# A change to a kernel

A Trainium2 kernel in raw Bass. Each change is traced through the code before it is run; then its result is given, and at the end why.

## The inputs

From the reference program:

~~~python
D_MODEL = 1024
BATCH = 1
SEQ = 512
DEPTH = 1
CHUNK = 64
A_HEADS = D_MODEL // 128
A_HEAD_DIM = 64
A_LEFT_CHUNKS = 8
A_BAND = A_LEFT_CHUNKS + 1
A_MAX_REL = 128
B_HEADS = D_MODEL // 128
B_Q_LORA = D_MODEL // 4
B_KV_LORA = D_MODEL // 8
B_NOPE = 64
B_ROPE = 32
B_V_DIM = 64
B_QK_DIM = B_NOPE + B_ROPE
ROPE_THETA = 10000.0
Q_BLOCK = 128
A_WIDTH = A_HEADS * A_HEAD_DIM
B_WIDTH = B_HEADS * B_V_DIM
D_MIX = A_WIDTH + B_WIDTH
IN_COLS = 3 * A_WIDTH + B_Q_LORA + B_KV_LORA + B_ROPE
D_FF = ((8 * D_MODEL // 3 + 127) // 128) * 128
EPS = 1e-6
NEG_INF = -1e30
CONV_WIDTH = D_MODEL // 2
RWKV_WIDTH = D_MODEL - CONV_WIDTH
RWKV_HEAD = 64
RWKV_HEADS = RWKV_WIDTH // RWKV_HEAD
CONV_K = 31
DECAY_LORA = 64
A_LORA = 64
GATE_LORA = 160
D_FF_2 = 2816
FFN_CONV_K = 3
N_RWKV_IN = 3 * RWKV_WIDTH + DECAY_LORA + A_LORA + GATE_LORA
N_IN = 2 * CONV_WIDTH + N_RWKV_IN
RMS_EPS = 1e-6
LN_EPS = 1e-5
LNX_EPS = 64e-5
_drawn_inputs = setup_inputs
def setup_inputs(seed=0):
    out = dict(first_inputs(seed))
    for name, value in second_inputs(seed + 1).items():
        if name != "x":
            out[name + "_2"] = value
    return out
def setup_inputs(seed=0):
    import zlib
    import numpy as np
    out = dict(_drawn_inputs(seed))
    spreads = {}
    factors = {'mix_norm': 4.59,
     'a_q_norm': 8.0,
     'a_k_norm': 8.0,
     'b_q_lat_norm': 8.0,
     'b_kv_lat_norm': 7.97,
     'b_q_nope_norm': 8.0,
     'b_q_rope_norm': 8.0,
     'b_k_nope_norm': 8.0,
     'b_k_rope_norm': 8.0,
     'ffn2_norm': 2.696,
     'mix_pre_g_2': 2.737,
     'mix_post_g_2': 3.769,
     'conv_dw_b_2': 7.093,
     'conv_ln_g_2': 15.96,
     'conv_ln_b_2': 37.096,
     'w2_2': 5.873,
     'k_k_2': 39.82,
     'k_a_2': 3.992,
     'lnx_g_2': 18.68,
     'lnx_b_2': 50.85,
     'ffn_pre_g_2': 2.869,
     'ffn_post_g_2': 4.144,
     'ffn_dw_b_2': 7.506}
    for name, (base, spread) in spreads.items():
        noise = np.random.default_rng([zlib.crc32(name.encode()), seed]).standard_normal(out[name].shape)
        drawn = base * np.exp(spread * noise) if base else spread * noise
        out[name] = __import__('jax').numpy.asarray(drawn.astype(out[name].dtype))
    for name, factor in factors.items():
        out[name] = (out[name] * factor).astype(out[name].dtype)
    return out
~~~

## The kernel

This version passes the check below. Parts that the changes do not touch are left out, as marked.

~~~python
from contextlib import ExitStack
import numpy as np
import concourse.bass as bass
from concourse import mybir
P = 128
T = 512
NT = T // P
D = 1024
KD = D // P
DFF = 2816
KF = DFF // P
CH = 64
NC = T // CH
RING = 4
SLAB = KD * P
DOWN_CUT = [(0, 8), (8, 16), (16, 22)]
CONV_K = 31
# ... lines 18 to 25 left out
SLABS = [("gu1", 2 * KF), ("down1", 24), ("in1", 16), ("uq", 2), ("ukv", 1), ("out1", 8),
         ("gu2", 2 * KF), ("down2", 24), ("in2", 23), ("out2", 8), ("up", 2 * KF), ("down3", 24)]
def starts(items):
    at, n = {}, 0
    for name, count in items:
        at[name] = n
        n += count
    return at, n
SLAB_AT, N_SLABS = starts(SLABS)
N_LOADS = -(-N_SLABS // RING) * RING
VEC_COLS = [("ffn1_norm", 8), ("mix_norm", 8), ("a_q_norm", 1), ("a_k_norm", 1), ("b_q_lat_norm", 2),
            ("b_kv_lat_norm", 1), ("b_q_nope_norm", 1), ("b_q_rope_norm", 1), ("b_k_nope_norm", 1),
            ("b_k_rope_norm", 1), ("ffn2_norm", 8), ("final_norm", 8), ("ada_b", 48),
# ... lines 39 to 43 left out
BOTH_COLS = [("ident", 128), ("head2", 2), ("ones", 1)]
BLOCK1_COLS = [("head4", 4), ("quarter", 1), ("swap", 128)]
BLOCK2_COLS = [("eye64", 64), ("su", 64), ("iu", 64), ("niu", 64), ("np0", 64), ("nq0", 64),
               ("off32", 64), ("off64", 64), ("center", 128), ("block", 128), ("mean512", 128), ("keep", 512)]
BOTH_AT, N_BOTH = starts(BOTH_COLS)
# ... lines 49 to 55 stand in the diff
RK_STEPS = ["tv", "tk tb tq", "ar+p0", "mr+mt", "q0", "q1 p1", "x", "p2+r1", "q2", "r2 q3", "r3", "rt1", "y1", "r4",
            "rt2", "y2", "r5", "w+z", "g+rho", "hd", "y", "d"]
def recurrence_plan():
    plan, made, unit = {}, 0, 0
    first = RK_STEPS.index("q0") + 1
    order = [(0, step) for step in RK_STEPS[:-1]] + [(1, step) for step in RK_STEPS[:first]] + [(0, RK_STEPS[-1])] + \
        [(1, step) for step in RK_STEPS[first:]]
    for half, step in order:
        for g in range(2):
            for item in step.split():
                parts = item.split("+")
# ... lines 67 to 102 left out
def build(nc, x_in, slabs, ada_in, vec_in, both_in, block1_in, block2_in, rope_in, relb_in, lora_in, g2b_in,
          y_out):
    ctx = ExitStack()
    with ctx:
# ... lines 107 to 127 left out
        mod_t, small_t = place("mod", 48 + 32), place("small", 256)
# ... lines 129 to 132 left out
        xT, h_hi, h_lo = tiles(xT_t, KD), tiles(hi_t, KD), tiles(lo_t, KD)
        w_raw, w_hi, w_lo = (tiles(t, RING, SLAB) for t in (wraw_t, whi_t, wlo_t))
        tmp = tiles(tmp_t, 6)
        act_hi, act_lo = tiles(acth_t, KF), tiles(actl_t, KF)
        def slot(name, at, n, dt=F32, w=T):
# ... lines 138 to 173 left out
        mid_a = slot("mid_a", 0, KD)
        mid_h = tiles(place("mid_h", KD * T, offset=h_at), KD)
        bank_pair = [ctx.enter_context(nc.psum_tensor(f"banks{i}", [P, 2 * T], F32)) for i in range(4)]
        bank = [bank_pair[i // 2][:, T * (i % 2):T * (i % 2) + T] for i in range(8)]
        def vec(k, j=0, n=1):
            return vec_t[:, VEC_AT[k] + j:VEC_AT[k] + j + n]
        def const(k):
            for t, at, cols in ((both_t, BOTH_AT, BOTH_COLS), (block1_t, BLOCK1_AT, BLOCK1_COLS),
                                (block2_t, BLOCK2_AT, BLOCK2_COLS)):
                if k in at:
                    return t[:, at[k]:at[k] + dict(cols)[k]]
# ... lines 185 to 189 left out
        n_std, n_rs = small_t[:, 0:4], small_t[:, 4:8]
        both_ms, both_std, both_rs2, both_rs = (small_t[:, 8 + 4 * i:12 + 4 * i] for i in range(4))
# ... lines 192 to 198 left out
        def S(name):
            if name not in sems:
                sems[name] = ctx.enter_context(nc.semaphore(name))
            return sems[name]
# ... lines 203 to 265 left out
        def _(sp):
            for dst, src in ((both_t, both_in), (vec_t, vec_in)):
                sp.dma_start(dst[:, :], src).then_inc(S("tables_in"), 16)
            for h in range(2):
                sp.dma_start(xT[:, 4 * h:4 * h + 4, :], x_in[:, 4 * h:4 * h + 4, :]).then_inc(S(f"x_in{h}"), 16)
                for r in (2 * h, 2 * h + 1):
                    sp.dma_start(w_raw[:, r, :], slabs[r]).then_inc(S(f"w_raw_in{r}"), 16)
            sp.dma_start(block1_t[:, :], block1_in).then_inc(S("block1_in"), 16)
            reordered, after = SLAB_AT["in2"] // RING, -(-SLAB_AT["out2"] // RING)
            with sp.Fori(1, reordered) as i:
                for r in range(RING):
                    sp.wait_ge(S("slab_done"), i * RING + (r + 1 - RING))
                    sp.dma_start(w_raw[:, r, :], slabs[i * RING + r]).then_inc(S(f"w_raw_in{r}"), 16)
            for n in range(reordered * RING, after * RING):
                sp.wait_ge(S("slab_done"), n + 1 - RING)
                sp.dma_start(w_raw[:, n % RING, :], slabs[slab_source(n)]).then_inc(S(f"w_raw_in{n % RING}"), 16)
            with sp.Fori(after, N_LOADS // RING) as i:
                for r in range(RING):
# ... lines 284 to 290 stand in the diff
        def _(pool):
            def split(n, r, loads):
                pool.wait_ge(S(f"w_raw_in{r}"), loads)
                pool.nop(nofuse=True)
                nc.gpsimd.tensor_scalar(w_hi[:, r, :], w_raw[:, r, :], 1.0, 1.0, ALU.mult, ALU.mult).then_inc(S("w_hi"), 1)
                pool.wait_ge(S("w_hi"), n + 1)
                nc.gpsimd.tensor_tensor(w_lo[:, r, :], w_raw[:, r, :], w_hi[:, r, :], ALU.subtract).then_inc(S("w_split"), 1)
            def normalise(t):
                _, _, L = pair_step(t)
                pool.wait_ge(S("row_recip"), t + 1)
# ... lines 301 to 308 stand in the diff
                    split(i * RING + r, r, i * 16 + 16)
            for n in range(before * RING, SLAB_AT["out1"] + 3):
                split(n, n % RING, 16 * (n // RING + 1))
            nc.gpsimd.memset(maskb[:, 0, :], 0.0).then_inc(S("mask_made"), 1)
            pool.wait_ge(S("mask_made"), 1)
            nc.gpsimd.memset(maskb[0:CH, 0, T - CH:T], -1e30).then_inc(S("mask_made"), 1)
            for t in range(8 * NT):
# ... lines 316 to 324 stand in the diff
            def passes(out, hi, lo, rhs_hi, rhs_lo, start, stop):
                mm(out, hi, rhs_hi, start=start, stop=False, skip_group_check=True)
                mm(out, hi, rhs_lo, start=False, stop=False, skip_group_check=True)
                return mm(out, lo, rhs_hi, start=False, stop=stop, skip_group_check=True)
            def product(out, n, r, act_h, act_l, ks=range(KD), first=0, start=True, stop=True, wait_k=None, at_slab=0):
                pe.wait_ge(S("w_split"), n + 1)
                for i, k in enumerate(ks):
                    if wait_k is not None:
                        wait_k(k)
                    w = slice(P * (at_slab + i), P * (at_slab + i) + P)
                    hi, lo = w_hi[:, r, w], w_lo[:, r, w]
                    a, b = start and i == 0, stop and i == len(ks) - 1
                    last = passes(out, hi, lo, act_h[:, first + k, :], act_l[:, first + k, :], a, b)
# ... lines 338 to 344 stand in the diff
                            wait_bank(n)
                            pe.wait_ge(S("w_split"), at + n + 1)
                        if n == 0:
                            wait_k(k)
                        w, r = slice(P * k, P * k + P), (at + n) % RING
# ... lines 350 to 357 stand in the diff
                mm(out, act_h[:, k, tok], w_lo[:, r, w], start=False, stop=False, skip_group_check=True)
                return mm(out, act_l[:, k, tok], w_hi[:, r, w], start=False, stop=stop, skip_group_check=True)
            def stat(out, square, mask, start, width):
                for t in range(NT):
                    last = mm(out[:, width * t:width * t + width], square[:, P * t:P * t + P], mask,
                              start=start and t == 0, stop=True, skip_group_check=True)
                return last
# ... lines 365 to 375 left out
            def norm_stats(name):
                if name == "ffnpre":
                    for j in range(KD):
                        pe.wait_ge(S("pre_square"), j + 1)
# ... lines 380 to 389 stand in the diff
                pe.wait_ge(S("gained_square"), 8)
                stat(bank[4], tmp[:, 3, :], const("ones"), False, 1).then_inc(S("gained_stat"), 1)
            def norm_spread(name):
                q = NORMS.index(name)
# ... lines 394 to 410 stand in the diff
            def down(name, o, done, done_at, norm):
                at = SLAB_AT[name]
                for m in range(KD):
                    if m >= 4:
                        pe.wait_ge(S(done), done_at + m - 3)
                    elif name == "down3":
# ... lines 417 to 424 left out
                if norm in LATE:
                    return
                norm_stats(norm)
                if norm == "mixpre":
                    gained_stats()
                    pe.wait_ge(S("both_rs"), 1)
                    spread(bank[6], both_rs, 1).then_inc(S("both_spread"), 1)
                    pe.wait_ge(S("norm_rs"), NORMS.index(norm) + 1)
                    spread(bank[5], n_rs, 1).then_inc(S("norm_spread"), 1)
                else:
                    norm_spread(norm)
            pe.wait_ge(S("tables_in"), 32)
# ... lines 437 to 459 left out
            for m in range(16):
                if m == 0:
                    first_two(at, after_norm("mix"), lambda n: pe.wait_ge(S("x_new"), 5 + n), "mix")
                elif 2 <= m < 12:
                    if m >= 4:
                        pe.wait_ge(S("in1_raw"), m - 3)
                    product(bank[m % 4], at + m, (at + m) % RING, h_hi, h_lo).then_inc(S("slab_done"), 1)
                elif m >= 12:
                    pe.wait_ge(S("w_split"), at + m + 1)
# ... lines 469 to 486 left out
            for t in range(14):
# ... lines 488 to 494 left out
                if t in (0, 3, 6):
                    pe.wait_ge(S("w_split"), n + 1)
# ... lines 497 to 611 left out
            def project(m):
                before = m - 4
# ... lines 614 to 621 left out
            def free_banks(name, g, half):
                _, b, _, parts = RK_PLAN[half, name, g]
                for bk in range(b, b + parts):
                    if bk in last_use:
                        before, value = last_use[bk]
# ... lines 627 to 709 left out
            def recurrence(half):
# ... lines 711 to 791 left out
                for c in range(1, NC - 1):
                    for g in range(2):
# ... lines 794 to 802 left out
                        src = mHD if c == 1 else mS
# ... lines 804 to 842 left out
            def conv_stats():
                for j in range(4):
                    pe.wait_ge(S("conv_square"), j + 1)
                    stat(bank[7], conv_square[j], const("ones"), j == 0, 1).then_inc(S("conv_stat"), 1)
            def conv_spread():
                pe.wait_ge(S("conv_rs"), 1)
                pe.wait_ge(S("conv_d"), 4)
                spread(bank[6], n_rs, 1).then_inc(S("conv_spread"), 1)
            first_two(at, after_norm("mixpre"), lambda n: pe.wait_ge(S("x_new"), 21 + n))
# ... lines 852 to 876 left out
            for m in range(4, KD):
                pe.wait_ge(S("mid_a"), m - 3)
                product(bank[m % 4], at + m, (at + m) % RING, h_hi, h_lo).then_inc(S("slab_done"), 1)
            norm_stats("mixpost")
            norm_spread("mixpost")
            norm_stats("ffnpre")
            norm_spread("ffnpre")
            at = SLAB_AT["up"]
            def up_pair(i, u):
                for m in range(2):
                    n = 2 * u + m
                    pe.wait_ge(S("taps"), i * 4 + (n + 1))
                    product(bank[n], i * 4 + (at + n), (at + n) % RING, h_hi, h_lo).then_inc(S("slab_done"), 1)
            first_two(at, after_norm("ffnpre"), lambda n: pe.wait_ge(S("taps"), n + 1))
            up_pair(0, 1)
            with pe.Fori(1, KF // 2) as i:
                up_pair(i, 0)
                up_pair(i, 1)
            down("down3", 2 * KF, "mid_h", 0, "ffnpost")
        @block.scalar
        def _(act):
            f = nc.scalar.activation
            def norm_squares(name, src, wait=None):
                if name == "ffnpre":
                    for j in range(KD):
                        wait(j)
                        if j >= 4:
                            act.wait_ge(S("pre_stat"), j - 3)
                        f(tmp[:, j % 4, :], src[:, j, :], ACT.Square).then_inc(S("pre_square"), 1)
                    act.wait_ge(S("pre_stat"), 8)
# ... lines 907 to 917 stand in the diff
                    if name == "mixpre":
                        if j >= 3:
# ... lines 920 to 939 stand in the diff
                        f(h_hi[:, j, :], tmp[:, 4 + j % 2, :], ACT.Copy).then_inc(S("norm_hi"), 1)
            def gate_up(name, o):
                with act.Fori(0, KF // 2) as i:
# ... lines 943 to 947 left out
            norm_squares("ffn1", xT, lambda j: act.wait_ge(S(f"x_in{j // 4}"), 16) if j % 4 == 0 else None)
# ... lines 949 to 954 left out
            norm_squares("mix", xT, lambda j: act.wait_ge(S("x_new"), j + 1))
            act.wait_ge(S("slab_done"), SLAB_AT["in1"])
# ... lines 957 to 962 left out
            for i, name in enumerate(IN1_RAW + LATENT_RAW):
# ... lines 964 to 967 left out
                if i == 3:
                    act.wait_ge(S("hd_stat"), 4)
                    f(hd_rs["lat"][:, 0:4], bank[7][:, 0:4], ACT.Sqrt, bias=EPS, scale=1.0 / 256).then_inc(S("hd_std"), 1)
                    f(hd_rs["lat"][:, 4:8], bank[7][:, 4:8], ACT.Sqrt, bias=EPS, scale=1.0 / 128).then_inc(S("hd_std"), 1)
                    f(hd_rs["lat"][:, 8:12], bank[7][:, 8:12], ACT.Sqrt, bias=EPS, scale=1.0 / 32).then_inc(S("hd_std"), 1)
                if i == 11:
                    act.wait_ge(S("hd_stat"), 12)
                    f(hd_rs["main"], bank[5][:, 0:64], ACT.Sqrt, bias=EPS, scale=1.0 / 64).then_inc(S("hd_std"), 1)
                if i == 21:
                    act.wait_ge(S("hd_stat"), 22)
                    up = hd_rs["up"]
                    f(up[:, 0:32], bank[7][:, 0:32], ACT.Sqrt, bias=EPS, scale=1.0 / 64).then_inc(S("hd_std"), 1)
                    f(up[:, 32:64], bank[7][:, 32:64], ACT.Sqrt, bias=EPS, scale=1.0 / 32).then_inc(S("hd_std"), 1)
                    f(up[:, 64:96], bank[7][:, 64:96], ACT.Sqrt, bias=EPS, scale=1.0 / 64).then_inc(S("hd_std"), 1)
                    act.dma_start(rope, rope_in).then_inc(S("rope_in"), 16)
            def softmax(t):
                _, _, L = pair_step(t)
# ... lines 985 to 991 left out
            def keep_turned(t):
                _, _, L = pair_step(t)
                for e in range(2) if t < late_steps else range(1):
# ... lines 995 to 997 left out
                    f(probT[t % 2][:, e, 0:L], bank[4 + e][:, 0:L], ACT.Copy).then_inc(S(f"probT{e}"), 1)
            def out_hi(p):
                act.wait_ge(S("values"), NT * p + NT)
                f(h_hi[:, p, :], bank[values_bank(p)][:, :], ACT.Copy).then_inc(S("o_hi"), 1)
# ... lines 1002 to 1013 left out
            norm_squares("ffn2", xT, lambda j: act.wait_ge(S("x_new"), 8 + j + 1))
            act.wait_ge(S("slab_done"), SLAB_AT["gu2"])
# ... lines 1016 to 1021 left out
            norm_squares("mixpre", xT, lambda j: act.wait_ge(S("x_new"), 16 + j + 1))
# ... lines 1023 to 1025 left out
            def raw_in(m):
                n, r = slab_of_shift(m), shift_rows(m)
                act.wait_ge(S("slab_done"), SLAB_AT["in2"] + n + 1)
                if m == 0:
                    act.wait_ge(S("keep_mu"), 1)
                f(shift_tile(m), bank[n % 4][r, :], ACT.Copy, scale=keep_mu[r, mu_of(m):mu_of(m) + 1]).then_inc(S("in2_raw"), 1)
            def gate_in(j):
                act.wait_ge(S("slab_done"), SLAB_AT["in2"] + conv_slab(j) + 2)
# ... lines 1034 to 1036 left out
            def move(name, dst, g, half, scale=1.0):
                act.wait_ge(S("rk_mm"), RK_PLAN[half, name, g][0])
                f(rows(dst, g), made_at(half, name, g), ACT.Copy, scale=scale).then_inc(S("rk_" + name), 1)
            def inverse_root(first, eps, scale, done):
                for g in range(2):
                    f(bank[6 + g][:, :], bank[6 + g][:, :], ACT.Ln, bias=eps, scale=scale).then_inc(S("rk_ln"), 1)
# ... lines 1043 to 1062 left out
            def decays(half, g):
# ... lines 1064 to 1066 left out
                f(upto, cum, ACT.Exp, scale=-DECAY).then_inc(S("rk_exp"), 1)
                f(inverse, cum, ACT.Exp, scale=DECAY).then_inc(S("rk_exp"), 1)
                f(before, without, ACT.Exp, scale=-DECAY).then_inc(S("rk_exp"), 1)
            def recurrence(half):
# ... lines 1071 to 1105 left out
                else:
# ... lines 1107 to 1110 left out
                    f(n_std, bank[7][:, 0:4], ACT.Sqrt, bias=1e-5, scale=1.0 / 512).then_inc(S("conv_std"), 1)
                    for j in range(4):
                        act.wait_ge(S("conv_t"), j + 1)
                        f(conv_out[:, j, :], conv_out[:, j, :], ACT.Silu, bias=vec("conv_ln_b", j)).then_inc(S("conv_silu"), 1)
# ... lines 1115 to 1154 left out
            recurrence(0)
            values_turned(1)
            recurrence(1)
# ... lines 1158 to 1164 stand in the diff
                    act.wait_ge(S("up_product"), i * 2 + (u + 1))
                    for m in range(2):
                        n = 2 * u + m
                        act.wait_ge(S("slab_done"), i * 4 + (SLAB_AT["up"] + n + 1))
                        w2 = vec_t[:, bass.ds(i * 12 + (VEC_AT["ffn_dw_w"] + 3 * n + 2), 1)]
                        b = vec_t[:, bass.ds(i * 4 + (VEC_AT["ffn_dw_b"] + n), 1)]
                        f(tmp[:, n, :], bank[n][:, :], ACT.Identity, bias=b, scale=w2).then_inc(S("tap2"), 1)
                    act.wait_ge(S("taps"), i * 4 + (4 + 2 * u + 1))
                    f(tmp[:, 2 * u, :], tmp[:, 2 * u, :], ACT.Silu).then_inc(S("up_silu"), 1)
            norm_squares("ffnpost", mid_h, lambda j: act.wait_ge(S("mid_h"), j + 1))
        @block.vector
        def _(dve):
            v = nc.vector
            step = [0]
            def link(ins):
                step[0] += 1
                ins.then_inc(S("vector_step"), 1)
                dve.wait_ge(S("vector_step"), step[0])
            def sum_squares(name, j):
                if not 1 <= j <= 6:
                    return
                q = SUMMED.index(name)
                dve.wait_ge(S("norm_square"), 8 * q + j + 1)
                if 6 * q + j > 1:
                    dve.wait_ge(S("norm_acc"), 6 * q + j - 1)
                v.tensor_tensor(tmp[:, 4, :], tmp[:, 4, :], tmp[:, j % 2, :], ALU.add).then_inc(S("norm_acc"), 1)
                if name == "mixpre":
# ... lines 1192 to 1194 left out
                    v.tensor_tensor(tmp[:, 5, :], tmp[:, 5, :], tmp[:, 2 + j % 2, :], ALU.add).then_inc(S("gained_acc"), 1)
            def norm_rs(name):
                q = NORMS.index(name)
                dve.wait_ge(S("norm_std"), q + 1)
# ... lines 1199 to 1229 stand in the diff
                    dve.wait_ge(S("norm_hi"), 8 * HI_AT[name] + j + 1)
                    t = tmp[:, 4 + j % 2, :]
                    if name in shf:
                        v.scalar_tensor_tensor(out=h_lo[:, j, :], in0=t, scalar=shf[name][:, j:j + 1], in1=h_hi[:, j, :],
                                               op0=ALU.add, op1=ALU.subtract).then_inc(S("norm_lo"), 1)
                    else:
                        v.tensor_tensor(h_lo[:, j, :], t, h_hi[:, j, :], ALU.subtract).then_inc(S("norm_lo"), 1)
# ... lines 1237 to 1243 stand in the diff
                lo(KD - 1)
            def norm_add(name, src):
                norm_rs(name)
# ... lines 1247 to 1254 stand in the diff
                dve.wait_ge(S(product), i * 2 + ((o if product == "ff_product" else 0) + u + 3))
                hi = acth_t[:, bass.ds(at * T, T)]
                v.tensor_copy(hi, t).then_inc(S("act_hi"), 1)
                dve.wait_ge(S("act_hi"), i * 2 + (o + u + 1))
                v.tensor_tensor(actl_t[:, bass.ds(at * T, T)], t, hi, ALU.subtract).then_inc(S("act_lo"), 1)
            def gate_up(name, o):
                at = SLAB_AT[name]
                with dve.Fori(0, KF // 2) as i:
# ... lines 1263 to 1274 left out
            def modulation(a, loads, u):
                dve.wait_ge(S(f"ada_in{u}"), loads)
                v.tensor_tensor_reduce(out=adaw[:, u, :], in0=adaw[:, u, :], in1=silc, scale=1.0, scalar=0.0,
                                       op0=ALU.mult, op1=ALU.add, accum_out=mod_sum).then_inc(S("ada_row"), 1)
# ... lines 1279 to 1281 left out
            def gains_made():
                link(v.tensor_tensor(mod, mod, vec("ada_b", 0, 48), ALU.add))
                link(v.scalar_tensor_tensor(out=gs["mixpre"], in0=mod[:, 8:16], scalar=1.0, in1=vec("mix_pre_g", 0, 8),
                                            op0=ALU.add, op1=ALU.mult))
                v.tensor_tensor(gs["mixpre"], gs["mixpre"], vec("final_norm", 0, 8), ALU.mult)
                v.scalar_tensor_tensor(out=gs["ffnpre"], in0=mod[:, 32:40], scalar=1.0, in1=vec("ffn_pre_g", 0, 8),
                                       op0=ALU.add, op1=ALU.mult)
                v.tensor_tensor(gp["mixpost"], mod[:, 16:24], vec("mix_post_g", 0, 8), ALU.mult)
                v.tensor_tensor(gp["ffnpost"], mod[:, 40:48], vec("ffn_post_g", 0, 8), ALU.mult)
            def add_half(o, at, n_slabs, scale, norm):
                for m in range(KD):
                    sum_squares(norm, m - 1)
                    dve.wait_ge(S("slab_done"), at + n_slabs * (m + 1))
# ... lines 1295 to 1302 stand in the diff
                    dve.wait_ge(S(name), _ + 1)
            dve.wait_ge(S("tables_in"), 32)
# ... lines 1305 to 1319 stand in the diff
            def apply(dst, gain, scale=None):
                r = applied[0]
                dve.wait_ge(S("hd_spread"), r + 1)
                ins = v.scalar_tensor_tensor(out=dst, in0=dst, scalar=gain, in1=bank[spread_bank(r)],
# ... lines 1324 to 1326 left out
            def split_latent(src, hi, lo):
                link(v.tensor_copy(hi, src))
                v.tensor_tensor(lo, src, hi, ALU.subtract).then_inc(S("cq_split"), 1)
            dest = [cq[:, 0, :], cq[:, 1, :], ckv[:, 0, :], kr[:, 0, :]] + [qa[:, j, :] for j in range(4)] + \
                   [ka[:, j, :] for j in range(4)] + [va[:, t, :] for t in range(NT)]
            link(v.tensor_scalar(gain_q[:, 0:1], vec("a_q_norm"), 64.0 ** -0.5, None, ALU.mult))
            link(v.tensor_scalar(gain_q[:, 1:2], vec("b_q_nope_norm"), 96.0 ** -0.5, None, ALU.mult))
            link(v.tensor_scalar(gain_q[:, 2:3], vec("b_q_rope_norm"), 96.0 ** -0.5, None, ALU.mult))
            for m in range(16):
                if m == 12:
                    dve.wait_ge(S("hd_std"), 4)
                    v.reciprocal(hd_rs["main"], hd_rs["main"]).then_inc(S("hd_rs"), 1)
                    for j in range(4):
                        apply(qa[:, j, :], gain_q[:, 0:1]).then_inc(S("hd_applied"), 1)
                    for j in range(2):
                        apply(ka[:, j, :], vec("a_k_norm")).then_inc(S("hd_applied"), 1)
                dve.wait_ge(S("slab_done"), SLAB_AT["in1"] + (m + 1 if m < 12 else 16))
                if m < 12:
                    v.tensor_tensor(dest[m], bank[m % 4], rs_copy, ALU.mult).then_inc(S("in1_raw"), 1)
                else:
                    v.tensor_scalar(dest[m], bank[m % 4], n_rs[:, m - 12:m - 11], None, ALU.mult).then_inc(S("in1_raw"), 1)
                if m == 5:
                    dve.wait_ge(S("hd_std"), 3)
                    v.reciprocal(hd_rs["lat"], hd_rs["lat"]).then_inc(S("hd_rs"), 1)
                if m == 6:
# ... lines 1352 to 1354 left out
                    apply(cq[:, 1, :], vec("b_q_lat_norm", 1)).then_inc(S("hd_applied"), 1)
# ... lines 1356 to 1358 left out
                    apply(ckv[:, 0, :], vec("b_kv_lat_norm")).then_inc(S("hd_applied"), 1)
                    dve.wait_ge(S("hd_applied"), 2)
                    split_latent(ckv[:, 0, :], ckv_hi[:, 0, :], ckv_lo[:, 0, :])
                if m == 8:
                    apply(kr[:, 0, :], vec("b_k_rope_norm")).then_inc(S("hd_applied"), 1)
# ... lines 1364 to 1366 left out
            for t in range(14):
                if t in (2, 5, 13):
                    dve.wait_ge(S("slab_done"), SLAB_AT["uq"] + (2, 5, 13).index(t) + 1)
# ... lines 1370 to 1373 left out
                if 1 <= t < 3:
                    apply(ka[:, t + 1, :], vec("a_k_norm")).then_inc(S("hd_applied"), 1)
            dve.wait_ge(S("hd_std"), 7)
            v.reciprocal(hd_rs["up"], hd_rs["up"]).then_inc(S("hd_rs"), 1)
            def late_norm(j):
                if j < 10:
                    if j < 4:
                        dst, gain = qn[:, j, :], gain_q[:, 1:2]
                    elif j < 6:
                        dst, gain = qr[:, j - 4, :], gain_q[:, 2:3]
                    else:
                        dst, gain = kn[:, j - 6, :], vec("b_k_nope_norm")
                    apply(dst, gain).then_inc(S("hd_applied"), 1)
# ... lines 1387 to 1394 left out
                v.tensor_tensor(m, m, tmp[:, 4, :], ALU.add).then_inc(S("roped"), 1)
                dve.wait_ge(S("roped"), k + 1)
            def score_max(t):
                p, _, L = pair_step(t)
                for e in range(2):
# ... lines 1400 to 1407 left out
                    added = relb[:, b, T - L:T] if p < 4 else maskb[:, 0, T - L:T]
                    last = v.tensor_tensor_reduce(out=prob[:, 2 * (t % 4) + e, 0:L], in0=bank[2 * (t % 2) + e][:, 0:L],
                                                  in1=added, scale=1.0, scalar=LOWEST, op0=ALU.add, op1=ALU.max,
                                                  accum_out=of_step(row_max, t)[:, e:e + 1])
                link(last)
                v.tensor_scalar(of_step(row_nmax, t), of_step(row_max, t), -1.0, None, ALU.mult).then_inc(S("row_nmax"), 1)
            def row_recip(t):
                dve.wait_ge(S("probs"), 2 * t + 2)
                v.reciprocal(of_step(row_sum, t), of_step(row_sum, t)).then_inc(S("row_recip"), 1)
            def keep_turned(t):
                _, _, L = pair_step(t)
# ... lines 1419 to 1422 left out
            def out_lo(p):
                dve.wait_ge(S("o_hi"), p + 1)
                v.tensor_tensor(h_lo[:, p, :], bank[values_bank(p)][:, :], h_hi[:, p, :], ALU.subtract).then_inc(S("o_lo"), 1)
            for i in range(8 * NT + 4):
# ... lines 1427 to 1432 left out
                if 1 <= i <= 8 * NT:
                    row_recip(i - 1)
                if 1 <= i <= 13:
# ... lines 1436 to 1444 stand in the diff
                modulation(a, 16 * (a // 2 + 1), a % 2)
            gains_made()
            add_half(16, SLAB_AT["down2"], 3, 0.5, "mixpre")
            dve.wait_ge(S("block1_in"), 32)
            norm_split("mixpre", gs["mixpre"])
            v.tensor_scalar(keep_mu, vec("mu", 0, 15), -1.0, 1.0, ALU.mult, ALU.add).then_inc(S("keep_mu"), 1)
            link(v.tensor_scalar(omka, vec("k_a", 0, 4), -1.0, 1.0, ALU.mult, ALU.add))
            def shifted(m):
                r, dst = shift_rows(m), shift_tile(m)
                dve.wait_ge(S("in2_raw"), m + 1)
                v.scalar_tensor_tensor(out=dst[:, 1:T], in0=bank[slab_of_shift(m) % 4][r, 0:T - 1], scalar=vec("mu", mu_of(m))[r, :],
                                       in1=dst[:, 1:T], op0=ALU.mult, op1=ALU.add).then_inc(S("in2_shifted"), 1)
# ... lines 1457 to 1459 left out
            def masked(dst, src, mask, g):
                return v.tensor_tensor(rows(dst, g), src, every_chunk(const(mask)), ALU.mult)
            def keys(half, g):
# ... lines 1463 to 1465 left out
                v.tensor_scalar(keys_of[half][g], rk_k[:, 2 * half + g, :], vec("k_k", 2 * half + g), None, ALU.mult)\
                    .then_inc(S("rk_kk"), 1)
            def prepare(half, g):
# ... lines 1469 to 1475 left out
                v.tensor_tensor(without, cum, rk_w[half][:, g, :], ALU.subtract).then_inc(S("rk_cum"), 1)
# ... lines 1477 to 1494 left out
            def convolve(n):
                for k, j in taps[done[0]:done[0] + n]:
                    w, out, before = vec("conv_w", CONV_K * j + k), tap_sum(k, j), tap_sum(k - 1, j)
                    if k == 0:
# ... lines 1499 to 1501 left out
                        v.tensor_scalar(out, tap_source(k, j), w, vec("conv_b", j), ALU.mult, ALU.add).then_inc(S("conv"), 1)
# ... lines 1503 to 1509 left out
            def factors(half, g):
# ... lines 1511 to 1513 left out
                upto, inverse, before = decay_of[half][g]
# ... lines 1515 to 1521 left out
                v.tensor_tensor(w_, kn_, before, ALU.mult).then_inc(S("rk_factors"), 1)
            def recurrence(half):
# ... lines 1524 to 1540 left out
                for g in range(2):
                    dve.wait_ge(S("rk_p0"), n0 + g + 1)
                    v.tensor_tensor(rows(mR, g), rows(mP, g), every_chunk(const("eye64")), ALU.add).then_inc(S("rk_r0"), 1)
# ... lines 1544 to 1595 left out
                if half:
                    dve.wait_ge(S("conv_std"), 1)
                    v.reciprocal(n_rs, n_std).then_inc(S("conv_rs"), 1)
# ... lines 1599 to 1604 left out
                for c in range(1, NC - 1):
                    for g in range(2):
                        dve.wait_ge(S(f"rk_step{g}"), (NC - 2) * half + c)
                        dve.wait_ge(S("rk_hd"), n0 + g + 1)
                        v.scalar_tensor_tensor(out=mS[:, g, CH * (c + 1):CH * (c + 2)], in0=bank[6 + g][:, CH * c:CH * c + CH],
                                               scalar=d_end[half][:, 8 * g + c:8 * g + c + 1], in1=mHD[:, g, CH * c:CH * c + CH],
                                               op0=ALU.mult, op1=ALU.add).then_inc(S(f"rk_state{g}"), 1)
# ... lines 1612 to 1621 left out
            def final_norm(j):
                if j == 0:
                    dve.wait_ge(S("norm_spread"), NORMS.index("mixpre") + 1)
# ... lines 1625 to 1652 left out
            def mix_split(j):
                src = conv_out[:, j, :] if j < 4 else rk_r[:, j - 4, :]
                link(v.tensor_copy(h_hi[:, j, :], src))
                v.tensor_tensor(h_lo[:, j, :], src, h_hi[:, j, :], ALU.subtract).then_inc(S("mix_split"), 1)
# ... lines 1657 to 1663 left out
            out(1)
            dve.wait_ge(S("rk_out"), 4)
            for j in range(4, 8):
# ... lines 1667 to 1674 stand in the diff
            with dve.Fori(0, KF // 2) as i:
                for u in range(2):
                    for m in range(2):
# ... lines 1678 to 1680 left out
                        v.scalar_tensor_tensor(out=tmp[:, n, 1:T], in0=bank[n][:, 0:T - 1], scalar=w[1], in1=tmp[:, n, 1:T],
                                               op0=ALU.mult, op1=ALU.add).then_inc(S("tap1"), 1)
                        dve.wait_ge(S("tap1"), i * 4 + (n + 1))
                        v.scalar_tensor_tensor(out=tmp[:, n, 2:T], in0=bank[n][:, 0:T - 2], scalar=w[0], in1=tmp[:, n, 2:T],
                                               op0=ALU.mult, op1=ALU.add).then_inc(S("taps"), 1)
                    dve.wait_ge(S("up_silu"), i * 2 + (u + 1))
                    dve.wait_ge(S("taps"), i * 4 + (4 + 2 * u + 2))
                    dve.wait_ge(S("act_lo"), i * 2 + (2 * KF + u + 1))
                    v.tensor_tensor(tmp[:, 4 + u, :], tmp[:, 2 * u, :], tmp[:, 2 * u + 1, :], ALU.mult).then_inc(S("up_product"), 1)
# ... lines 1690 to 1697 stand in the diff
def _slabs(w, order=None):
    k, m = w.shape[0] // P, w.shape[1] // P
    return w.reshape(k, P, m, P).transpose(2, 1, 0, 3).reshape(m, P, k * P)
def _layout(inp):
# ... lines 1702 to 1738 left out
    pair = lambda v, n: _columns(np.tile(v, n), 1)
# ... lines 1740 to 1779 left out
~~~

## The check

Each version is built for the chip and then run in the instruction-level simulator with its race detector on. The run must end, and the outputs must be finite and agree with the reference within bounds. A version can fail by a data race, a semaphore race, a deadlock, NaN or inf, wrong values, a read of memory that it has not written, or a refusal by the build. The simulator fills memory that was never written with NaN and refuses most reads of bytes that still belong to an earlier tile. The race detector takes semaphore waits and drains, with what follows from them, as order. Queue order serves between TensorE's matmuls and transposes, except in the row-tile case below; on another engine it does not order a compute instruction's write after an earlier compute instruction's read, whatever the distance. It also counts as data races, when nothing orders them, two engines on one PSUM bank and 32-partition quadrant, reads included; two matmuls from different row tiles of one tiling mode into one bank and quadrant; and two Pool instructions in which different Q7 cores both read or both write the same 16 partitions, the cores being counted from each operand's start partition. A wait on an engine's compute instruction covers its earlier compute instructions. Most reads of SBUF or PSUM bytes last written under another tensor's name are refused, padding included.

## Change 1, to the kernel above

~~~diff
--- before.py
+++ after.py
@@ -49,7 +49,7 @@
 BLOCK1_AT, N_BLOCK1 = starts(BLOCK1_COLS)
 BLOCK2_AT, N_BLOCK2 = starts(BLOCK2_COLS)
 HI_AT = {"ffn1": 0, "mix": 1, "ffn2": 2, "mixpre": 3, "ffnpre": 4}
-SCALED_AT = {"ffn1": 0, "mix": 1, "ffn2": 2, "mixpre": 3, "mixpost": 4, "ffnpre": 5, "ffnpost": 6}
+SCALED_AT = {"mixpre": 0, "mixpost": 1, "ffnpre": 2, "ffnpost": 3}
 NORMS = ["ffn1", "mix", "ffn2", "mixpre", "mixpost", "ffnpre", "ffnpost"]
 LATE = ["ffn1", "mix", "ffn2"]
 SUMMED = [n for n in NORMS if n != "ffnpre"]
@@ -284,7 +284,7 @@
                     sp.wait_ge(S("slab_done"), i * RING + (r + 1 - RING))
                     sp.dma_start(w_raw[:, r, :], slabs[i * RING + r]).then_inc(S(f"w_raw_in{r}"), 16)
             for j in range(KD):
-                sp.wait_ge(S("norm_lo"), 8 * NORMS.index("ffnpost") + j + 1)
+                sp.wait_ge(S(("x_even", "x_odd")[j % 2]), 4 + j // 2 + 1)
                 sp.dma_start(y_out[:, j, :], xT[:, j, :]).then_inc(S("y_out"), 16)
             sp.wait_ge(S("y_out"), 16 * KD)
         @block.gpsimd
@@ -301,8 +301,11 @@
                 for e in range(2):
                     p = prob[:, 2 * (t % 4) + e, 0:L]
                     nc.gpsimd.tensor_scalar(p, p, of_step(row_sum, t)[:, e:e + 1], None, ALU.mult).then_inc(S("probs_normed"), 1)
-            for r in range(RING):
-                split(r, r, 16)
+            def add(name, src):
+                for j in range(1, KD, 2):
+                    pool.wait_ge(S("norm_t"), 8 * SCALED_AT[name] + j + 1)
+                    nc.gpsimd.tensor_tensor(xT[:, j, :], xT[:, j, :], src[:, j, :], ALU.add).then_inc(S("x_odd"), 1)
+            pool.wait_ge(S("w_split"), RING)
             before = SLAB_AT["out1"] // RING
             with pool.Fori(1, before) as i:
                 for r in range(RING):
@@ -316,9 +319,18 @@
                 normalise(t)
             for n in range(SLAB_AT["out1"] + 3, (before + 2) * RING):
                 split(n, n % RING, 16 * (n // RING + 1))
-            with pool.Fori(before + 2, N_LOADS // RING) as i:
+            added = (SLAB_AT["up"] + 3) // RING
+            with pool.Fori(before + 2, added) as i:
                 for r in range(RING):
                     split(i * RING + r, r, i * 16 + 16)
+            for n in range(added * RING, (added + 1) * RING):
+                if n == SLAB_AT["up"] + 3:
+                    add("mixpost", mid_a)
+                split(n, n % RING, 16 * (n // RING + 1))
+            with pool.Fori(added + 1, N_LOADS // RING) as i:
+                for r in range(RING):
+                    split(i * RING + r, r, i * 16 + 16)
+            add("ffnpost", mid_h)
         @block.tensor
         def _(pe):
             mm = nc.tensor.matmul
@@ -338,7 +350,7 @@
                 return last
             def first_two(at, wait_k, wait_bank, late=None):
                 for k in range(KD):
-                    if late and k == 5:
+                    if late == "mix" and k == 5:
                         norm_stats(late)
                     for n in range(2):
                         if k == 0:
@@ -350,8 +362,10 @@
                         last = passes(bank[n], w_hi[:, r, w], w_lo[:, r, w], h_hi[:, k, :], h_lo[:, k, :], k == 0, k == KD - 1)
                         if k == KD - 1:
                             last.then_inc(S("slab_done"), 1)
-                if late:
+                if late == "mix":
                     norm_spread(late)
+                elif late:
+                    norm_stats(late)
             def turned_passes(out, act_h, act_l, k, t, r, half, start, stop):
                 tok, w = slice(P * t, P * t + P), slice(T * half, T * half + T)
                 mm(out, act_h[:, k, tok], w_hi[:, r, w], start=start, stop=False, skip_group_check=True)
@@ -380,10 +394,10 @@
                         stat(bank[7], tmp[:, j % 4, :], const("ones"), j == 0, 1).then_inc(S("pre_stat"), 1)
                     return
                 q = SUMMED.index(name)
+                pe.wait_ge(S("norm_square"), 8 * q + 8)
+                stat(bank[7], tmp[:, 1, :], const("ones"), True, 1).then_inc(S("norm_stat"), 1)
                 pe.wait_ge(S("norm_acc"), 6 * q + 6)
-                stat(bank[7], tmp[:, 4, :], const("ones"), True, 1).then_inc(S("norm_stat"), 1)
-                pe.wait_ge(S("norm_square"), 8 * q + 8)
-                stat(bank[7], tmp[:, 1, :], const("ones"), False, 1).then_inc(S("norm_stat"), 1)
+                stat(bank[7], tmp[:, 4, :], const("ones"), False, 1).then_inc(S("norm_stat"), 1)
             def gained_stats():
                 pe.wait_ge(S("gained_acc"), 6)
                 stat(bank[4], tmp[:, 5, :], const("ones"), True, 1).then_inc(S("gained_stat"), 1)
@@ -394,17 +408,19 @@
                 pe.wait_ge(S("norm_rs"), q + 1)
                 spread(bank[6], n_rs, 1).then_inc(S("norm_spread"), 1)
             def after_norm(name):
-                q = NORMS.index(name)
+                q = HI_AT[name]
                 return lambda k: pe.wait_ge(S("norm_lo"), 8 * q + k + 1)
             def gate_up(name, o, norm):
                 at = SLAB_AT[name]
-                def pair(i, u):
+                def pair(i, u, late=None):
                     pe.wait_ge(S("ff_product"), i * 2 + (o + u + 1))
                     for m in range(2):
                         n = 2 * u + m
                         product(bank[n], i * 4 + (at + n), (at + n) % RING, h_hi, h_lo).then_inc(S("slab_done"), 1)
+                        if n == 2 and late:
+                            norm_spread(late)
                 first_two(at, after_norm(norm), lambda n: pe.wait_ge(S("ff_product"), o + 1), norm)
-                pair(0, 1)
+                pair(0, 1, norm)
                 with pe.Fori(1, KF // 2) as i:
                     pair(i, 0)
                     pair(i, 1)
@@ -907,11 +923,7 @@
                     f(n_std, bank[7][:, 0:4], ACT.Sqrt, bias=EPS, scale=1.0 / D).then_inc(S("norm_std"), 1)
                     return
                 q = SUMMED.index(name)
-                for j in range(KD):
-                    if wait is not None:
-                        wait(j)
-                    if j and name in ("ffn1", "mix"):
-                        norm_hi(name, j - 1)
+                def square(j):
                     if j >= 3:
                         act.wait_ge(S("norm_acc"), 6 * q + j - 2)
                     f(tmp[:, j % 2 if j else 4, :], src[:, j, :], ACT.Square).then_inc(S("norm_square"), 1)
@@ -920,20 +932,43 @@
                             act.wait_ge(S("gained_acc"), j - 2)
                         f(tmp[:, 2 + j % 2 if j else 5, :], src[:, j, :], ACT.Square, scale=vec("final_norm", j))\
                             .then_inc(S("gained_square"), 1)
-                if name in LATE:
-                    for j in range(KD) if name == "ffn2" else (KD - 1,):
-                        norm_hi(name, j)
+                if name == "ffn1":
+                    act.wait_ge(S("tables_in"), 32)
+                    for h in range(2):
+                        for j in range(4 * h, 4 * h + 4):
+                            wait(j)
+                            late_hi(name, j)
+                            if j % 2:
+                                slab_hi(j // 2)
+                        if h == 0:
+                            square(0)
+                    for j in range(1, KD):
+                        square(j)
+                else:
+                    for j in range(KD):
+                        wait(j)
+                        if name == "mix":
+                            late_hi(name, j)
+                        if name == "ffn2" and j == KD - 1:
+                            for i in range(KD):
+                                late_hi(name, i)
+                        if name not in LATE and j == KD - 2:
+                            f(small_t[:, 254:255], small_t[:, 255:256], ACT.Sqrt)
+                        square(j)
                 act.wait_ge(S("norm_stat"), 2 * q + 2)
                 f(n_std, bank[7][:, 0:4], ACT.Sqrt, bias=EPS, scale=1.0 / D).then_inc(S("norm_std"), 1)
                 if name == "mixpre":
                     act.wait_ge(S("both_ms"), 1)
                     f(both_std, both_ms, ACT.Sqrt, bias=EPS, scale=1.0 / D).then_inc(S("both_std"), 1)
-            def norm_hi(name, only=None):
-                for j in range(KD) if only is None else (only,):
+            def late_hi(name, j):
+                gain = vec({"ffn1": "ffn1_norm", "mix": "mix_norm", "ffn2": "ffn2_norm"}[name], j)
+                f(h_hi[:, j, :], xT[:, j, :], ACT.Copy, scale=gain).then_inc(S("norm_hi"), 1)
+            def slab_hi(n):
+                act.wait_ge(S(f"w_raw_in{n}"), 16)
+                f(w_hi[:, n, :], w_raw[:, n, :], ACT.Copy).then_inc(S("w_hi"), 1)
+            def norm_hi(name):
+                for j in range(KD):
                     act.wait_ge(S("norm_t"), 8 * SCALED_AT[name] + j + 1)
-                    if name in LATE:
-                        f(h_hi[:, j, :], tmp[:, 2 + j % 2, :], ACT.Copy).then_inc(S("norm_hi"), 1)
-                        continue
                     if name in shf:
                         f(h_hi[:, j, :], tmp[:, 4 + j % 2, :], ACT.Identity, bias=shf[name][:, j:j + 1]).then_inc(S("norm_hi"), 1)
                     else:
@@ -1158,7 +1193,7 @@
             centred(1)
             centred_rs(1)
             norm_squares("mixpost", mid_a, lambda j: act.wait_ge(S("mid_a"), j + 1))
-            norm_squares("ffnpre", xT, lambda j: act.wait_ge(S("norm_lo"), 8 * NORMS.index("mixpost") + j + 1))
+            norm_squares("ffnpre", xT, lambda j: act.wait_ge(S(("x_even", "x_odd")[j % 2]), j // 2 + 1))
             norm_hi("ffnpre")
             with act.Fori(0, KF // 2) as i:
                 for u in range(2):
@@ -1199,31 +1234,24 @@
                 v.reciprocal(n_rs, n_std).then_inc(S("norm_rs"), 1)
                 if name == "mixpre":
                     dve.wait_ge(S("norm_rs"), q + 1)
-                    link(v.tensor_tensor(both_ms, n_rs, n_rs, ALU.mult))
                     dve.wait_ge(S("gained_stat"), 2)
-                    v.tensor_tensor(both_ms, both_ms, bank[4][:, 0:4], ALU.mult).then_inc(S("both_ms"), 1)
+                    link(v.tensor_tensor(bank[4][:, 4:8], bank[4][:, 0:4], n_rs, ALU.mult))
+                    v.tensor_tensor(both_ms, bank[4][:, 4:8], n_rs, ALU.mult).then_inc(S("both_ms"), 1)
                     dve.wait_ge(S("both_std"), 1)
-                    link(v.reciprocal(both_rs2, both_std))
-                    v.tensor_tensor(both_rs, both_rs2, n_rs, ALU.mult).then_inc(S("both_rs"), 1)
+                    link(v.reciprocal(bank[4][:, 8:12], both_std))
+                    v.tensor_tensor(both_rs, bank[4][:, 8:12], n_rs, ALU.mult).then_inc(S("both_rs"), 1)
                     dve.wait_ge(S("both_spread"), 1)
                     return
                 dve.wait_ge(S("norm_spread"), q + 1)
-            def gained(name, gain, j):
-                at = 8 * NORMS.index(name)
-                if j >= 2:
-                    dve.wait_ge(S("norm_lo"), at + j - 1)
-                if name != "ffn1":
-                    dve.wait_ge(S("x_new"), 16 if name == "ffn2" else j + 1)
-                v.tensor_scalar(tmp[:, 2 + j % 2, :], xT[:, j, :], gain[:, j:j + 1], None, ALU.mult).then_inc(S("norm_t"), 1)
             def late_rs(name, dst):
                 norm_rs(name)
                 v.tensor_copy(dst, bank[6]).then_inc(S("rs_copied"), 1)
                 dve.wait_ge(S("rs_copied"), LATE.index(name) + 1)
-            def gained_lo(name, j):
-                if j < 0:
-                    return
+            def late_lo(name, j):
+                gain = vec({"ffn1": "ffn1_norm", "mix": "mix_norm", "ffn2": "ffn2_norm"}[name], j)
                 dve.wait_ge(S("norm_hi"), 8 * HI_AT[name] + j + 1)
-                v.tensor_tensor(h_lo[:, j, :], tmp[:, 2 + j % 2, :], h_hi[:, j, :], ALU.subtract).then_inc(S("norm_lo"), 1)
+                v.scalar_tensor_tensor(out=h_lo[:, j, :], in0=xT[:, j, :], scalar=gain, in1=h_hi[:, j, :],
+                                       op0=ALU.mult, op1=ALU.subtract).then_inc(S("norm_lo"), 1)
             def norm_split(name, gain):
                 norm_rs(name)
                 def lo(j):
@@ -1237,7 +1265,7 @@
                 for j in range(KD):
                     if j >= 2:
                         lo(j - 2)
-                        dve.wait_ge(S("norm_lo"), 8 * NORMS.index(name) + j - 1)
+                        dve.wait_ge(S("norm_lo"), 8 * HI_AT[name] + j - 1)
                     v.scalar_tensor_tensor(out=tmp[:, 4 + j % 2, :], in0=xT[:, j, :], scalar=gain[:, j:j + 1], in1=bank[6][:, :],
                                            op0=ALU.mult, op1=ALU.mult).then_inc(S("norm_t"), 1)
                 lo(KD - 2)
@@ -1247,8 +1275,10 @@
                 for j in range(KD):
                     v.scalar_tensor_tensor(out=src[:, j, :], in0=src[:, j, :], scalar=gp[name][:, j:j + 1], in1=bank[6][:, :],
                                            op0=ALU.mult, op1=ALU.mult).then_inc(S("norm_t"), 1)
+                    if j % 2:
+                        continue
                     dve.wait_ge(S("norm_t"), 8 * SCALED_AT[name] + j + 1)
-                    v.tensor_tensor(xT[:, j, :], xT[:, j, :], src[:, j, :], ALU.add).then_inc(S("norm_lo"), 1)
+                    v.tensor_tensor(xT[:, j, :], xT[:, j, :], src[:, j, :], ALU.add).then_inc(S("x_even"), 1)
             def hidden(i, u, o, product):
                 t = tmp[:, 4 + u, :]
                 at = i * 2 + u
@@ -1295,8 +1325,8 @@
                     v.scalar_tensor_tensor(out=xT[:, m, :], in0=bank[m % 4][:, :], scalar=scale, in1=xT[:, m, :],
                                            op0=ALU.mult, op1=ALU.add).then_inc(S("x_new"), 1)
                     if norm == "mix":
-                        gained(norm, vec("mix_norm", 0, 8), m)
-                        gained_lo(norm, m - 1)
+                        if m:
+                            late_lo(norm, m - 1)
             for name, n in (("ff_product", 2), ("act_lo", 2), ("taps", 4), ("up_product", 2)):
                 for _ in range(n):
                     v.memset(small_t[:, 255:256], 0.0).then_inc(S(name), 1)
@@ -1305,15 +1335,18 @@
             for j in range(KD):
                 if j % 4 == 0:
                     dve.wait_ge(S(f"x_in{j // 4}"), 16)
-                gained("ffn1", vec("ffn1_norm", 0, 8), j)
+                late_lo("ffn1", j)
+                if j % 2:
+                    n = j // 2
+                    dve.wait_ge(S("w_hi"), n + 1)
+                    v.tensor_tensor(w_lo[:, n, :], w_raw[:, n, :], w_hi[:, n, :], ALU.subtract).then_inc(S("w_split"), 1)
+            for j in range(1, 7):
                 sum_squares("ffn1", j)
-                gained_lo("ffn1", j - 1)
-            gained_lo("ffn1", KD - 1)
             late_rs("ffn1", tmp[:, 0, :])
             dve.wait_ge(S("silu_c"), 1)
             gate_up("gu1", 0)
             add_half(0, SLAB_AT["down1"], 3, 0.5, "mix")
-            gained_lo("mix", KD - 1)
+            late_lo("mix", KD - 1)
             rs_copy = vb[:, 0, :]
             late_rs("mix", rs_copy)
             applied = [0]
@@ -1436,9 +1469,7 @@
                     late_norm(i - 1)
             add_half(8, SLAB_AT["out1"], 1, 1.0, "ffn2")
             for j in range(KD):
-                gained("ffn2", vec("ffn2_norm", 0, 8), j)
-                gained_lo("ffn2", j - 1)
-            gained_lo("ffn2", KD - 1)
+                late_lo("ffn2", j)
             late_rs("ffn2", tmp[:, 0, :])
             gate_up("gu2", KF)
             for a in range(2 * KF, 48):
@@ -1667,8 +1698,8 @@
                 mix_split(j)
             for m in range(KD):
                 dve.wait_ge(S("slab_done"), SLAB_AT["out2"] + m + 1)
+                v.tensor_copy(mid_a[:, m, :], bank[m % 4][:, :]).then_inc(S("mid_a"), 1)
                 sum_squares("mixpost", m - 1)
-                v.tensor_copy(mid_a[:, m, :], bank[m % 4][:, :]).then_inc(S("mid_a"), 1)
             dve.wait_ge(S("x_final"), 8)
             norm_add("mixpost", mid_a)
             norm_split("ffnpre", gs["ffnpre"])
@@ -1690,8 +1721,8 @@
                     hidden(i, u, 2 * KF, "up_product")
             for m in range(KD):
                 dve.wait_ge(S("slab_done"), SLAB_AT["down3"] + 3 * (m + 1))
+                v.tensor_copy(mid_h[:, m, :], bank[m % 4][:, :]).then_inc(S("mid_h"), 1)
                 sum_squares("ffnpost", m - 1)
-                v.tensor_copy(mid_h[:, m, :], bank[m % 4][:, :]).then_inc(S("mid_h"), 1)
             norm_add("ffnpost", mid_h)
 def _columns(v, n):
     return np.ascontiguousarray(np.asarray(v).reshape(n, P).T)
~~~

### Trace

1. The diff in order.
   - `SCALED_AT` has four names.
   - SP stores wait on `x_even`/`x_odd`.
   - Pool drops its first four splits, gains `add`, and its tail loop is cut in three.
   - PE: `first_two` and `pair` move the statistics and spread; `norm_stats` swaps its halves; `after_norm` indexes by `HI_AT`.
   - ACT makes `h_hi` from `xT` (`late_hi`), makes `w_hi` slots 0 to 3 (`slab_hi`), and adds a dummy Sqrt on `small_t` 254/255.
   - ACT's "ffnpre" squares wait on `x_even`/`x_odd`.
   - DVE: `both_*` scratch moves to `bank[4]`; `gained` becomes `late_lo`; `norm_add` handles even j only; "ffn1" makes `w_lo` 0 to 3; `mid_a`/`mid_h` copies precede `sum_squares`.

2. Do the `norm_t` counts agree? `gained` no longer increments. The remaining printed increments are "mixpre" 1..8, "mixpost" 9..16, "ffnpre" 17..24 and "ffnpost" 25..32. `8 * SCALED_AT[name] + j + 1` gives exactly these ranges.

3. Do the `norm_lo` counts agree? `late_lo` gives 8 each for three norms (24), "mixpre" 25..32, "ffnpre" 33..40; `norm_add` no longer counts. `HI_AT` is 0,1,2,3,4, so `after_norm("ffnpre")` starts at 33, and `norm_split` at j=2 waits 33 after `lo(0)`. Both match.

4. First slabs. SP loads x half 0, slabs 0 and 1, x half 1, slabs 2 and 3. ACT waits `w_raw_in{n}` 16, writes `w_hi[n]` and brings `w_hi` to n+1. DVE waits that count, subtracts and brings `w_split` to n+1. Could Pool's increments mix with these? Pool waits `w_split` >= 4 first, and DVE reached 4 only after `w_hi` 4, so Pool's first `w_hi` increment is the fifth. Slot 0 is reloaded after `slab_done` 1, which follows PE's `w_split` wait and hence ACT's and DVE's reads of `w_raw`. Closed.

5. "ffn1". ACT writes `h_hi` 0..7, waiting for `tables_in` and `x_in0`/`x_in1`. DVE's `late_lo` waits `norm_hi` j+1. Square 0 goes to `tmp[4]`, squares 1..7 alternate `tmp[1]`,`tmp[0]`; square 3 waits `norm_acc` 1, square 7 waits 5. DVE sums 1..6 after its lo parts, none of which waits on a square. No cycle. `late_rs` writes `tmp[0]` only after `norm_spread`, which follows the last sum.

6. "mix". At m=1 DVE computes x 1, then `late_lo(0)` waits `norm_hi` 9. ACT makes that after `x_new` 1, before square 0. At m=7, `sum_squares(6)` waits `norm_square` 15; square 6 needs `norm_acc` 10, given at m=5. Is `h_hi` still being read by PE? `x_new` 1 follows a `down1` `slab_done`, later on PE than all of gu1. DVE's read of fresh `xT[j]` is ordered through ACT's `x_new` wait and `norm_hi`.

7. "ffn2". The `h_hi` buffer feeds out1. ACT writes it only at j=7, after waiting `x_new` 16, hence after out1's last product. Squares 0..6 come before, which is what DVE's sums need. DVE's `late_lo` follows all of `add_half`. Closed.

8. PE order: `norm_stats` now starts bank 7 with `tmp[1]` after all eight squares, and adds `tmp[4]` after `norm_acc`. The first stat carries `start` at t=0 and the second none, so the sum accumulates; the Trainium skill's PSUM page says a start clears the bank's written bits and later matmuls add where set. Can product n=2 of gu2 overwrite `bank[2]` or `bank[3]` before DVE's out1 reads, now that the spread comes later? `first_two` waited `norm_lo` 17..24, which DVE issues after all out1 reads. `ff_product` 24 is met by gu1's 22 plus 2 memsets. The spread after n=2 needs `norm_rs`, then ACT's `norm_std`, neither of which needs n=3. In "mix", bank 2 still follows the spread.

9. `bank[4]` scratch. DVE waits `gained_stat` 2, then writes columns 4:8 from 0:4 and `n_rs`: one PSUM input, fp32 output, as the skill's PSUM page requires of VectorE. `link` orders the next read; reciprocal into 8:12 is linked too. After `gained_stats`, PE waits `both_rs`, so nothing on PE touches bank 4 meanwhile. ACT only reads `both_ms` in SBUF. No bank collision.

10. Dummy Sqrt. Who writes `small_t[:, 255:256]`? DVE's initial memsets do. ACT runs this only for "mixpre", "mixpost" and "ffnpost" at j=6, after waits on later DVE instructions. Column 254's other use would lie in left-out lines 192 to 198; the printed names stop short of it.

11. `add` on Pool. Slab starts: in1 68, out1 87, gu2 95, in2 163, out2 186, up 194, down3 238; total 262, loads 264. `before` is 21 and `added` is 197//4 = 49. Loops cover 92..195, 196..199 and 200..263, with no gap; slab 196 waits 16·50 = 800 on `w_raw_in0`. `add("mixpost")` runs before slab 197. Does it starve anyone? It needs `norm_t` 10,12,14,16, which need out2 finished, slabs up to 193, already split. PE needs 197 only at up's fourth product, after "ffnpre". No deadlock. The last `add` follows slab 263, whose load needs `slab_done` 260.

12. `xT` sharing. DVE adds even j, Pool odd j, with `src[:, j]` ordered by `norm_t`. DVE waited `x_final` 8 first, so Pool inherits that. ACT's ffnpre square j waits `x_even` or `x_odd` at j//2+1. DVE's `norm_split` reads odd tiles after `norm_std`, which follows all squares. SP waits 4+j//2+1: j=0 gives 5, j=7 gives 8, the final counts. Pool operands are SBUF over 128 partitions, so each core keeps its own 16.

13. The `mid_a` copy before `sum_squares(m-1)`: at m=7 the sum waits square 6, which waits `mid_a` 7, already given. `mid_h` behaves alike. Both are written under the name that is read.

14. Forecast: every traced place closes. The riskiest new access is Pool's odd-tile update of `xT` beside DVE, closed by `pool.wait_ge(S("norm_t"), 8 * SCALED_AT[name] + j + 1)` before and the `x_odd` waits after. The remaining doubt lies in left-out lines that might use altered counts or column 254. A pass is expected.

Verdict before the run: it passes the check (chance of passing: 85 in 100).

### Result

The version passed the check.

## Why change 1 passed

A near version failed with a semaphore race:

~~~text
SemaphoreRace: Pool (I-278) increments semaphore 112:w_hi from 4 to 5 and is not ordered after DVE (I-8722)'s wait for it >= 4, which can be met by Activation (I-7640) (incremented it to 4) and also by this update: on hardware the wait may pass after either.
~~~

From that version to this one:

~~~diff
--- before.py
+++ after.py
@@ -306,4 +306,5 @@
                     pool.wait_ge(S("norm_t"), 8 * SCALED_AT[name] + j + 1)
                     nc.gpsimd.tensor_tensor(xT[:, j, :], xT[:, j, :], src[:, j, :], ALU.add).then_inc(S("x_odd"), 1)
+            pool.wait_ge(S("w_split"), RING)
             before = SLAB_AT["out1"] // RING
             with pool.Fori(1, before) as i:
~~~

The easiest place to break is the start of the slab splitting. The change gives slabs 0 to 3 to two other engines: ACT's `slab_hi` raises `w_hi` to 1..4, and DVE waits `dve.wait_ge(S("w_hi"), n + 1)` before it writes `w_lo` and raises `w_split`. Pool's `split` raises the same `w_hi` from slab 4 on.

`pool.wait_ge(S("w_split"), RING)` keeps these apart. `w_split` is 4 only after DVE's fourth subtraction, which follows its wait for `w_hi` 4. Every Pool increment is therefore ordered after all four DVE waits.

The near version lacks just this line. Its message names Pool's increment of `w_hi` from 4 to 5, DVE's wait for >= 4, and ACT's increment to 4. The other waits supply neither that order nor one after ACT's increment to 4. Slab 4's reload needs `slab_done` 1, which PE gives after `norm_lo` 8 and `w_split` 1 and 2. DVE issues `norm_lo` 8 before its wait for `w_hi` 4, and the `norm_hi` 8 that it waits for comes before ACT's increment of `w_hi` to 4.

The rule is that an increment which could also meet a wait must be ordered after it or after the increments that it counted. A pass in the simulator does not settle the chip.

The trace in hindsight. The forecast was right. Step 4 decided it: it asked whether Pool's increments of `w_hi` could mix with ACT's and closed that with Pool's wait for `w_split` 4, the very line the near version lacks. Step 1's summary that `norm_add` handles even j only is inexact, since it still scales all eight tiles, as step 2 counts, and leaves only the odd additions to Pool. The trace's slab starts (up at 194, `added` 49, the wait of 800) and the `norm_t` and `norm_lo` ranges recount correctly. Step 10 rested on left-out lines for column 254 of `small_t`; the pass settles that doubt, and the one about altered counts in left-out lines, for this checker.

To carry over. When the first increments of a counting semaphore move to another engine, check that the old engine's later increments are ordered after every wait on the earlier counts, or after the increments that those waits count.
